# A change to a kernel

A Trainium2 kernel in raw Bass. Each change is traced through the code before it is run; then its result is given, and at the end why.

## The inputs

From the reference program:

~~~python
D_MODEL = 1024
BATCH = 1
SEQ = 512
DEPTH = 1
D_MIX = 2 * D_MODEL
D_ATT = D_MIX // 2
ATT_HEAD_DIM = 64
ATT_HEADS = D_ATT // ATT_HEAD_DIM
ATT_STEPS = 128
DILATIONS = (1, 4, 16)
D_SSM = D_MIX - D_ATT
SSM_HEAD_DIM = 64
SSM_HEADS = D_SSM // SSM_HEAD_DIM
SSM_GROUPS = 2
SSM_STATE = 128
CONV_WIDTH = 4
CHUNK = 128
D_CONV = D_SSM + 2 * SSM_GROUPS * SSM_STATE
D_IN_PROJ = 4 * D_ATT + D_SSM + D_CONV + SSM_HEADS
SPLITS = (D_ATT, 2 * D_ATT, 3 * D_ATT, 4 * D_ATT, 4 * D_ATT + D_SSM, 4 * D_ATT + D_SSM + D_CONV)
NORM_EPS = 1e-5
N_MIXERS = 2
EPS = 1e-6
GDN_QK_HEADS = 8
GDN_V_HEADS = 16
GDN_HEAD_DIM = 128
GDN_CONV = 4
GDN_CHUNK = 64
GDN_QK_W = GDN_QK_HEADS * GDN_HEAD_DIM
GDN_V_W = GDN_V_HEADS * GDN_HEAD_DIM
GDN_CONV_W = 2 * GDN_QK_W + GDN_V_W
GDN_IN = GDN_CONV_W + GDN_V_W + 2 * GDN_V_HEADS
NSA_HEADS = 16
NSA_GROUPS = 4
NSA_HPG = NSA_HEADS // NSA_GROUPS
NSA_HEAD_DIM = 64
NSA_CMP_LEN = 32
NSA_CMP_STRIDE = 16
NSA_SLC_LEN = 64
NSA_TOP_K = 8
def setup_inputs(seed=0):
    out = dict(first_inputs(seed))
    for name, value in second_inputs(seed + 1).items():
        if name != "x":
            out[name + "_2"] = value
    return out
def setup_inputs(seed=0):
    import zlib
    import numpy as np
    out = dict(_drawn_inputs(seed))
    spreads = {}
    factors = {'conv_b': 3.586, 'ada_b_2': 5.19, 'gdn_norm_w_2': 3.151}
    for name, (base, spread) in spreads.items():
        noise = np.random.default_rng([zlib.crc32(name.encode()), seed]).standard_normal(out[name].shape)
        drawn = base * np.exp(spread * noise) if base else spread * noise
        out[name] = jnp.asarray(drawn.astype(out[name].dtype))
    for name, factor in factors.items():
        out[name] = (out[name] * factor).astype(out[name].dtype)
    return out
~~~

## The kernel

This version passes the check below. Parts that the changes do not touch are left out, as marked.

~~~python
from contextlib import ExitStack
import numpy as np
import concourse.bass as bass
from concourse import mybir
F32 = mybir.dt.float32
F32R = mybir.dt.float32r
ALU = mybir.AluOpType
ACT = mybir.ActivationFunctionType
P = 128
SEQ, D_MODEL = 512, 1024
TT = SEQ // P
KT = D_MODEL // P
HALF = KT // 2
# ... lines 14 to 54 left out
    def sb(self, name, shape, dt=F32):
        return self.enter_context(self.nc.sbuf_tensor(f"{self.name}_{name}", shape, dt))
    def psum(self, name, shape, dt=F32):
# ... lines 58 to 76 left out
    def did(self, ins):
        ins.then_inc(self.sem, 1)
        self.n += 1
        return self.n
    def wait(self, n=None):
        self.eng.wait_ge(self.sem, self.base + (self.n if n is None else n))
def three_products(nc, out, w_hi, w_lo, x_hi, x_lo, first, last):
    nc.tensor.matmul(out, w_hi, x_hi, start=first, stop=False, skip_group_check=True)
    nc.tensor.matmul(out, w_hi, x_lo, start=False, stop=False, skip_group_check=True)
    return nc.tensor.matmul(out, w_lo, x_hi, start=False, stop=last, skip_group_check=True)
def build(nc, a):
    ctx = ExitStack()
    with ctx:
        def sb(name, shape, dt=F32, c=ctx):
            return c.enter_context(nc.sbuf_tensor(name, shape, dt))
        masks = sb("masks", [P, 4, P])
        small = sb("small", [P, 16 * 5])
        cond = sb("cond", [P, KT])
        resid = sb("resid", [P, TT, D_MODEL])
        modc = sb("modc", [P, 3 * KT])
        row_f = sb("row_f", [P, TT])
        att_f = sb("att_f", [P, TT])
        wba = sb("wba", [P, KT, 2 * V_HEADS])
        wba_in = ctx.enter_context(nc.semaphore("wba_in"))
        raw = [sb(f"raw{i}", [P, HALF, COLS]) for i in range(2)]
        ahead = [ctx.enter_context(nc.semaphore(f"ahead{i}")) for i in range(2)]
        pool_dmas = [ctx.enter_context(nc.semaphore(f"pool_dma{i}")) for i in range(2)]
        with ExitStack() as first:
            tok = sb("tok", [P, TT, 3 * 1024], c=first)
            with ExitStack() as scans:
                xbc = sb("xbc", [P, CT1, SEQ], c=scans)
                dt = sb("dt", [P, TT, SSM_HEADS], c=scans)
                adt = sb("adt", [P, TT, SSM_HEADS], c=scans)
                with ExitStack() as heads:
                    qk = sb("qk", [P, 16, SEQ], c=heads)
                    projections1(nc, a, ahead, raw, masks, small, cond, resid, qk, tok, xbc, dt, adt)
                    attention(nc, a, resid, raw, masks, cond, qk, tok, pool_dmas)
                ssd(nc, a, ahead, raw, att_f, masks, small, tok, xbc, dt, adt)
            output_projection(nc, a, ahead, wba, wba_in, raw, masks, resid, row_f, tok[:, :, 1024:], a["w_out"], modc)
        with ExitStack() as second:
            z = sb("z", [P, TT, D_Z2], c=second)
            second_mixer(nc, a, ahead, wba, wba_in, raw, masks, resid, row_f, modc, small, z)
# ... lines 119 to 125 left out
class ConvStream:
# ... lines 127 to 150 left out
    def sum_taps(self, dve, b, pair):
        nc = self.nc
        tiles = [2 * pair + j for j in range(2)]
        step, step_of = 6 * pair, {}
        for k in range(CONV):
            for e in tiles:
# ... lines 157 to 163 left out
                else:
                    dve.wait_ge(self.tap_step, b * 12 + step_of[e])
                    ins = nc.vector.scalar_tensor_tensor(out=acc, in0=src, scalar=tap, in1=acc,
# ... lines 167 to 175 left out
        self.nc, self.raw, self.ahead, self.ahead_count = nc, raw, ahead, 16 * projection
        self.hi = [sb(f"w_hi{i}", [P, HALF, COLS], F32R) for i in range(2)]
        self.lo = [sb(f"w_lo{i}", [P, HALF, COLS], F32R) for i in range(2)]
        self.landed = [sem(f"landed{i}") for i in range(2)]
        self.hi_ready = sem("hi_ready")
# ... lines 181 to 183 left out
    def load_ahead(sp, ahead, to, w, order=(0, 1)):
# ... lines 185 to 196 left out
    def rest(self, engine, queue, s, n):
        queue.wait_ge(self.hi_ready, n * 2 + (s + 1))
        engine.tensor_tensor(self.lo[s][:], self.raw[s][:], self.hi[s][:], ALU.subtract)\
            .then_inc(self.lo_ready, 1)
    def wait_unit(self, pe, s, n):
        pe.wait_ge(self.lo_ready, n * 2 + (s + 3))
# ... lines 203 to 232 left out
        self.nc, self.raw, self.bias_row, self.a_log_row, self.dt, self.adt = nc, raw, bias_row, a_log_row, dt, adt
        self.shape = [P, TT, n_heads]
# ... lines 235 to 241 left out
        self.own = own = Own(dve, self.own_s)
# ... lines 243 to 251 left out
        nc, own = self.nc, self.own
# ... lines 253 to 268 left out
        own.did(nc.vector.scalar_tensor_tensor(out=q, in0=q, scalar=1.0, in1=z, op0=ALU.add, op1=ALU.mult))
# ... lines 270 to 272 left out
        own.did(nc.vector.scalar_tensor_tensor(out=self.dt, in0=x, scalar=0.0, in1=q, op0=ALU.max, op1=ALU.add))
# ... lines 274 to 277 left out
def projections1(nc, a, ahead, raw, masks, small, cond, resid, qk, tok, xbc, dt, adt):
    w_in = a["w_in"][0].rearrange("(k p) c -> p k c", p=P)
    xT = a["xT"].rearrange("(k p) t -> p k t", p=P)
    B_QK, B_V, B_X, B_Z = 4, 2, D_CONV1 // COLS, 4
# ... lines 282 to 660 left out
def ssd(nc, a, ahead, raw, att_f, masks, small, tok, xbc, dt, adt):
    ctx = Phase(nc, "ssd")
    with ctx:
        sb, sem = ctx.sb, ctx.sem
        G, GW = SSM_GROUPS, HPG * HD
        ident, upper, below, ones = (masks[:, m, :] for m in (IDENT, UPPER, BELOW, ONES))
        decays = sb("decays", [P, 3, TT, SSM_HEADS])
# ... lines 668 to 670 left out
        E = sb("E", [P, G, HPG, P])
# ... lines 672 to 694 left out
        steps_ok = sem("steps_ok")
# ... lines 696 to 700 left out
        e_ok = sem("e_ok")
# ... lines 702 to 908 left out
def output_projection(nc, a, ahead, wba, wba_in, raw, masks, resid, row_f, tokens, w_out, modc):
    w_v = w_out[0].rearrange("(k p) c -> p k c", p=P)
    w_next = a["gdn_w_in"][0].rearrange("(k p) c -> p k c", p=P)
    MT = 16
    UNITS = MT // HALF
# ... lines 914 to 920 left out
        m_hi = sb("m_hi", [P, MT, SEQ], F32R)
        m_lo = sb("m_lo", [P, MT, SEQ], F32R)
# ... lines 923 to 947 left out
        m_lo_ok = sem("m_lo_ok")
# ... lines 949 to 1021 left out
            def high(e):
                act.wait_ge(turned, e + 1)
                nc.scalar.activation(m_hi[:, e, :], ps_t[:, e % 4, :], ACT.Identity, scale=m_g[:, e:e + 1]).then_inc(m_hi_ok, 1)
# ... lines 1025 to 1074 left out
            def rest(u):
                w.rest(nc.vector, dve, u % 2, u // 2)
            def low(e):
                dve.wait_ge(m_hi_ok, e + 1)
                nc.vector.scalar_tensor_tensor(out=m_lo[:, e, :], in0=ps_t[:, e % 4, :], scalar=m_g[:, e:e + 1],
                                               in1=m_hi[:, e, :], op0=ALU.mult, op1=ALU.subtract).then_inc(m_lo_ok, 1)
# ... lines 1081 to 1139 left out
def second_mixer(nc, a, ahead, wba, wba_in, raw, masks, resid, row_f, modc, small, z):
# ... lines 1141 to 1143 left out
    B_CONV, B_Z, N_BA = D_CONV2 // COLS, D_Z2 // COLS, 2 * V_HEADS
    NB, HB = 2, 4
    ctx = Phase(nc, "mixer2")
    with ctx:
        sb, sem = ctx.sb, ctx.sem
        ident, upper, below, ones = (masks[:, m, :] for m in (IDENT, UPPER, BELOW, ONES))
        flat = lambda t: t.rearrange("p a b -> p (a b)")
        with ExitStack() as last:
            w3 = [last.enter_context(nc.sbuf_tensor(f"mixer2_w3_{n}", [P, HALF, COLS], F32R)) for n in ("hi", "lo")]
# ... lines 1153 to 1160 left out
        decays = sb("decays", [P, 3, TT, V_HEADS])
# ... lines 1162 to 1166 left out
        beta = sb("beta", [P, TT, V_HEADS])
        g = sb("g", [P, TT, V_HEADS])
        cw = sb("cw", [P, D_CONV2 // P, CONV])
        dsel = sb("dsel", [P, 3, 2 * HB, TT])
        gsel = sb("gsel", [P, 2 * HB, TT])
        bsel = sb("bsel", [P, 2 * HB, TT])
# ... lines 1173 to 1178 left out
        nbp = sb("nbp", [P, HB, 2, TT])
# ... lines 1180 to 1183 left out
        half = sb("half", [P, 2, HB * TT])
# ... lines 1185 to 1192 left out
        h_hi, h_lo = Halves(), Halves()
        h_hi.parts.append(sb("ha_hi", [P, HALF, SEQ], F32R))
        h_lo.parts.append(sb("ha_lo", [P, HALF, SEQ], F32R))
        with ExitStack() as early:
            h_hi.parts.append(early.enter_context(nc.sbuf_tensor("mixer2_hb_hi", [P, HALF, SEQ], F32R)))
            h_lo.parts.append(early.enter_context(nc.sbuf_tensor("mixer2_hb_lo", [P, HALF, SEQ], F32R)))
        vr_all = sb("vr", [P, 2, 2, TT, P])
        R = sb("R", [P, 2, P])
# ... lines 1201 to 1209 left out
        C = resid[:].rearrange("p t (m c) -> p (t m) c", c=P)
# ... lines 1211 to 1214 left out
        KKm = space_u[:, 0, 0:4]
# ... lines 1216 to 1219 left out
        steps, E = es[:, 0], es[:, 1]
# ... lines 1221 to 1226 stand in the diff
        diag = space_t[:, 0, 0:D_MODEL]
        scratch = [flat(ktok[:].rearrange("p j c e -> p (j c) e"))[:, D_MODEL * n:D_MODEL * (n + 1)] for n in range(2)]
        ps = ctx.psum("ps", [P, 8, COLS])
        psZp = ps[:, 0:2, :]
        psA, psZ = ps[:, 2:4, :], ps[:, 4:6, :]
# ... lines 1232 to 1250 left out
        zp_made, zp_half, zp_out = sem("zp_made"), sem("zp_half"), sem("zp_out")
# ... lines 1252 to 1255 left out
        sel_ok = sem("sel_ok")
# ... lines 1257 to 1262 left out
        steps_ok = sem("steps_ok")
        seg_made = sem("seg_made")
        e_ok = sem("e_ok")
        c_ok = sem("c_ok")
# ... lines 1267 to 1278 left out
        v_made, v_out, z_made, u_ok2 = (sem(n) for n in ("v_made", "v_out", "z_made", "u_ok2"))
# ... lines 1280 to 1289 left out
        m_turned, m_hi_ok, m_lo_ok = sem("m_turned"), sem("m_hi_ok"), sem("m_lo_ok")
        wo_in = [sem(f"wo_in{r}") for r in range(2)]
        wo_hi = sem("wo_hi")
        wo_lo = [sem(f"wo_lo{s}") for s in range(3)]
        yp_half, yp_made, yp_out = sem("yp_half"), sem("yp_made"), sem("yp_out")
# ... lines 1295 to 1297 left out
        added, sum_ok, factor_ok, last_ok = sem("added"), sem("sum_ok"), sem("factor_ok"), sem("last_ok")
# ... lines 1299 to 1306 stand in the diff
        OUT_LO = [w.lo[0], w.lo[1], w3[1]]
# ... lines 1308 to 1310 left out
        def out_rest(engine, queue, v):
            slot, r = OUT_UNITS[v][:2]
            queue.wait_ge(wo_hi, v + 1)
# ... lines 1314 to 1319 stand in the diff
                for kind in ("V", "Z", "T"):
                    if kind == "T" and lv == 2:
                        continue
                    parts += [(kind, lv, grp) for grp in range(2)]
            return parts
        def expand_group(engine, j, grp, compact, full, done):
            src = compact[:, 8 * j + 4 * grp:8 * j + 4 * grp + 4, :]
# ... lines 1327 to 1331 left out
        def _(sp):
# ... lines 1333 to 1345 left out
            def load_out(v):
                _, r, k, half = OUT_UNITS[v]
# ... lines 1348 to 1434 left out
        def _(pe):
# ... lines 1436 to 1461 left out
            for n in range(B_CONV):
                w.channels(pe, n, n % 2, ps, h_hi, h_lo, banks_free)
            pe.wait_ge(banks_free, B_CONV + 1)
            pe.wait_ge(g_ok, 1)
# ... lines 1466 to 1486 stand in the diff
                if j:
                    pe.wait_ge(sq_ok, at(i, 8, j - 1, 8))
                    pe.wait_ge(tok_out, at(i, 1, j - 1, 1))
                elif i == 0:
                    pe.wait_ge(banks_free, B_CONV + 2)
# ... lines 1492 to 1504 stand in the diff
                        mm = nc.tensor.matmul(psA[:, 1 - x, cols], st[:, slot, 1, cols], st[:, slot, x, cols],
                                              start=True, stop=True)
                mm.then_inc(kk_made, 1)
# ... lines 1508 to 1513 stand in the diff
            def turn_v(i, j):
# ... lines 1515 to 1517 left out
                else:
                    pe.wait_ge(e_ok, at(i, 1, HB - 1, 1))
# ... lines 1520 to 1552 left out
            def chunk_products(i, j, c, fill):
                slot, cols = j % 2, slice(c * P, (c + 1) * P)
# ... lines 1555 to 1568 left out
                    pe.wait_ge(u_ok2, at(i, 6, j, 6))
# ... lines 1570 to 1576 stand in the diff
                if c < TT - 1:
# ... lines 1578 to 1590 left out
            def turn_m(e, bank):
                pe.wait_ge(z_ok, 8 * (e // 2 + 1))
# ... lines 1593 to 1615 stand in the diff
                v = 4 + 2 * half + (k - 8) // HALF
                slot = OUT_UNITS[v][0]
                rows_t = slice(t * P, (t + 1) * P)
# ... lines 1619 to 1627 left out
            def last_fill(n):
# ... lines 1629 to 1633 left out
                if n == 5:
                    pe.wait_ge(wo_lo[0], 3)
                    pe.wait_ge(m_lo_ok, 12)
# ... lines 1637 to 1674 stand in the diff
# ... lines 1675 to 1679 left out
                        elif i == 0:
# ... lines 1681 to 1686 stand in the diff
# ... lines 1687 to 1717 left out
        def _(act):
# ... lines 1719 to 1737 left out
            nc.scalar.activation(beta[:], ba[:, :, 0:V_HEADS], ACT.Exp, scale=-1.0).then_inc(beta_step, 1)
# ... lines 1739 to 1741 left out
            def evacuate_z(u):
# ... lines 1743 to 1753 stand in the diff
# ... lines 1754 to 1765 left out
            def squares(i, j):
                act.wait_ge(turned, at(i, 1, j, 1))
                nc.scalar.activation(ktok[:, j], psW[:], ACT.Copy).then_inc(tok_out, 1)
                act.wait_ge(tok_out, at(i, 1, j, 1))
                for bank, to in ((psO, ssq), (psW, ssk)):
                    for c in range(TT):
                        nc.scalar.activation(bank[:, c, :], bank[:, c, :], ACT.Square, accum_out=to[:, j, c:c + 1])\
                            .then_inc(sq_ok, 1)
# ... lines 1774 to 1784 stand in the diff
                        .then_inc(cc_ok, 1)
            def evacuate(i, j, kind, lv, grp):
                q = 2 * lv + grp + 1
                ms4 = slice(4 * grp, 4 * grp + 4)
                src = psA[:, grp, :].rearrange("p (m c) -> p m c", c=P)
# ... lines 1790 to 1806 left out
            def high(e, bank):
                act.wait_ge(m_turned, e + 1)
                nc.scalar.activation(m_hi[:, e % 8, :], ps[:, bank, :], ACT.Identity, scale=m_g[:, e:e + 1])\
                    .then_inc(m_hi_ok, 1)
            def round_out(v, done, count):
                slot, r = OUT_UNITS[v][:2]
                act.wait_ge(wo_in[r], 16 * out_count(v, 1))
                act.wait_ge(done, count)
                nc.scalar.activation(OUT_HI[slot][:], raw[r][:], ACT.Copy).then_inc(wo_hi, 1)
            def evacuate_y(u):
                n, t = divmod(u, TT)
                act.wait_ge(yp_made, u + 1)
                nc.scalar.activation(partial[:, t, n * COLS:(n + 1) * COLS], psZp[:, u % 2, :], ACT.Copy).then_inc(yp_out, 1)
            def chunk_part(i, j, c, fill):
                if c:
                    act.wait_ge(qs_made, at(i, 3, j, c))
                    act.wait_ge(o_ok, at(i, 4, j, c))
                    for h in range(2):
                        nc.scalar.activation(qt[:, h, :], psO[:, h, :], ACT.Copy,
                                             scale=dsel[:, 0, 2 * j + h, c:c + 1]).then_inc(qt_ok, 1)
# ... lines 1827 to 1830 left out
                elif j:
# ... lines 1832 to 1842 stand in the diff
            evacuate_z(4)
            evacuate_z(5)
# ... lines 1845 to 1874 stand in the diff
                    evacuate_y(0)
                    evacuate_y(1)
# ... lines 1877 to 1898 stand in the diff
# ... lines 1899 to 1906 left out
                        elif n == 1:
                            if i == 0:
# ... lines 1909 to 1914 stand in the diff
                            nc.scalar.activation(row_b[:, b * COLS:(b + 1) * COLS], ps[:, 1, :], ACT.Copy).then_inc(gate_out, 1)
# ... lines 1916 to 1918 left out
            act.wait_ge(heads_out, NB)
# ... lines 1920 to 1930 left out
        def _(pool):
# ... lines 1932 to 1938 left out
            def log_decay_steps(i, j):
                if j:
                    pool.wait_ge(seg_made, at(i, 1, j - 1, 1))
                gs = gsel[:, 2 * j:2 * j + 2, :].rearrange("p h c -> p (h c)")
                nc.gpsimd.tensor_tensor(steps, upper.unsqueeze(1).broadcast_to([P, 8, P]),
                                        gs.unsqueeze(2).broadcast_to([P, 8, P]), ALU.mult).then_inc(steps_ok, 1)
# ... lines 1945 to 1949 left out
            def norm_factor(i, j):
                pool.wait_ge(osq_ok, at(i, 8, j, 8))
                nc.gpsimd.tensor_tensor(ms[:], sums[:, j % 2], qe[:, j, :].unsqueeze(1).broadcast_to([P, 2, TT]),
                                        ALU.add).then_inc(pool_s, 1)
# ... lines 1954 to 1970 stand in the diff
                        for b in range(2):
                            pool.wait_ge(spilled[b], 16 * (B_CONV // 2))
                    nc.gpsimd.tensor_tensor(PT[:, 8 * j:8 * j + 8, :].rearrange("p (h c) e -> p h c e", h=2),
                                            E.rearrange("p (h c) e -> p h c e", h=2),
                                            KQm.unsqueeze(1).broadcast_to([P, 2, TT, P]), ALU.mult).then_inc(pt_ok, 1)
                pool.wait_ge(kss_ok, at(i, 1, HB - 1, 1))
                nc.gpsimd.tensor_tensor(flat(rinv[:]), flat(kss[:]), half[:, 0, :], ALU.pow).then_inc(rinv_ok, 1)
# ... lines 1978 to 1985 stand in the diff
# ... lines 1986 to 1989 left out
                for j in range(HB):
                    if j:
                        norm_factor(i, j - 1)
                    if j + 2 < HB:
                        expand(i, j + 2, Tc, T, tx_ok)
                        pool.wait_ge(w_made, at(i, 4, j, 4))
# ... lines 1996 to 2001 stand in the diff
            for t in range(TT):
# ... lines 2003 to 2005 left out
                pool.wait_ge(pool_s, 2 + NB * HB + t + 1)
                nc.gpsimd.tensor_tensor(row_f[:, t:t + 1], row_f[:, t:t + 1], half[:, 1, 0:1], ALU.pow).then_inc(factor_ok, 1)
        @block.vector
        def _(dve):
# ... lines 2010 to 2040 left out
            for b in range(B_CONV):
# ... lines 2042 to 2045 left out
                if b == 1:
                    soft_steps.finish(dve).then_inc(g_ok, 1)
                    dve.wait_ge(beta_step, 1)
                    nc.vector.tensor_scalar(beta[:], beta[:], 1.0, None, ALU.add).then_inc(beta_step, 1)
                    dve.wait_ge(beta_step, 2)
                    nc.vector.reciprocal(beta[:], beta[:]).then_inc(beta_step, 1)
            def select(i):
                if i == 0:
# ... lines 2054 to 2064 stand in the diff
                dve.wait_ge(sq_ok, at(i, 8, j, 8))
# ... lines 2066 to 2068 left out
                own.wait()
# ... lines 2070 to 2077 left out
                    dve.wait_ge(pt_ok, at(i, 1, j - 1, 1))
# ... lines 2079 to 2091 stand in the diff
                                        ALU.mult).then_inc(scales_ok, 1)
# ... lines 2093 to 2095 left out
            def invert_16(i):
# ... lines 2097 to 2102 left out
                for s in range(15):
                    later, rows_s = slice(s + 1, 16), s + 1
                    shape = [P, 2, 15 - s, rows_s]
# ... lines 2106 to 2116 left out
                for grp in range(2):
                    expand_group(nc.vector, 0, grp, Tc, T, tx_ok)
            def doubled(i, j, kind, lv, grp):
# ... lines 2120 to 2126 stand in the diff
                    level = masks2[:, 2 + lv, :].bitcast(mybir.dt.int32)
                    nc.vector.copy_predicated(U[j % 2][:, 4 * grp:4 * grp + 4, :], level.unsqueeze(1).broadcast_to([P, 4, P]),
                                              psZ[:, grp, :].rearrange("p (m c) -> p m c", c=P)).then_inc(u_ok2, 1)
            def chunk_part(i, j, c, fill):
                slot = j % 2
                if c:
# ... lines 2133 to 2139 stand in the diff
                if c < TT - 1:
# ... lines 2141 to 2168 left out
                    nc.vector.tensor_copy(out, psO[:, 2:4, :]).then_inc(o_ok, 1)
# ... lines 2170 to 2175 stand in the diff
                        zz = z[:, c, at_z:at_z + P]
                        nc.vector.scalar_tensor_tensor(out=zz, in0=O[j % 2][:, h, c, :], scalar=rs[:, j % 2, h, c:c + 1],
                                                       in1=zz, op0=ALU.mult, op1=ALU.mult).then_inc(z_ok, 1)
            def low(e, bank):
                dve.wait_ge(m_hi_ok, e + 1)
# ... lines 2181 to 2205 stand in the diff
                        if parts:
                            if n < len(parts):
                                doubled(i, j + 1, *parts[n])
# ... lines 2209 to 2214 stand in the diff
                                                    modc[:, 2 * KT:].unsqueeze(2).broadcast_to([P, KT, P]), ALU.mult)\
                                .then_inc(gate_in, 1)
                    for c in range(TT):
                        chunk_part(i, j, c, fill)
                        if c == 1 and j:
# ... lines 2220 to 2228 stand in the diff
            for e in (14, 15):
                low(e, 15 - e)
            dve.wait_ge(gate_out, 2)
            dve.wait_ge(x_in, 16)
            dve.wait_ge(yp_out, 2 * TT)
# ... lines 2234 to 2299 left out
~~~

## The check

Each version is built for the chip and then run in the instruction-level simulator with its race detector on. The run must end, and the outputs must be finite and agree with the reference within bounds. A version can fail by a data race, a semaphore race, a deadlock, NaN or inf, wrong values, a read of memory that it has not written, or a refusal by the build. The simulator fills memory that was never written with NaN and refuses most reads of bytes that still belong to an earlier tile.

## Change 1, to the kernel above

~~~diff
--- before.py
+++ after.py
@@ -1221,6 +1221,7 @@
         O = [flat(es[:, s]).rearrange("p (h c e) -> p h c e", h=2, c=TT) for s in range(2)]
         vr = [vr_all[:, s] for s in range(2)]
         vst = flat(raw[1][:])[:, 0:2 * SEQ].rearrange("p (h t) -> p h t", h=2)
+        vr_first = flat(raw[1][:])[:, 2 * SEQ:].rearrange("p (h c e) -> p h c e", h=2, c=TT)
         m_hi, m_lo = h_hi, h_lo
         partial = z[:, :, 0:D_MODEL]
         row_g, row_b = flat(Uc[:]), flat(Tc[:])
@@ -1299,8 +1300,6 @@
         out_s = sem("out_s")
         S_COUNT = (0, 1, 3, 5)
         BY_POOL = (2, 4, 6)
-        PLAN = ("z", "z", "z", "b", "z", "b", "z", "z", "b", "z", "z", "b") + 8 * ("z",)
-        PLAN_Y = ("b", "m", "b", "y", "y", "b", "y", "y", "b", "y", "y", "y", "y")
         OUT_UNITS = ((0, 0, 0, 0), (1, 0, 4, 0), (0, 0, 0, 1), (1, 1, 4, 1),
                      (0, 0, 8, 0), (1, 0, 12, 0), (0, 0, 8, 1), (2, 1, 12, 1))
         OUT_HI = [w.hi[0], w.hi[1], w3[0]]
@@ -1314,6 +1313,8 @@
             engine.tensor_tensor(OUT_LO[slot][:], raw[r][:], OUT_HI[slot][:], ALU.subtract).then_inc(wo_lo[slot], 1)
         def at(i, per_head, j, k):
             return i * (HB * per_head) + (per_head * j + k)
+        def values_of(i, j):
+            return vr[j % 2] if i or j else vr_first
         def doubling_parts(j):
             parts = []
             for lv in range(3):
@@ -1466,21 +1467,26 @@
             for n, mask in enumerate((upper, below, ones)):
                 mm = nc.tensor.matmul(psA[:, 0, n * P:n * P + TT * V_HEADS], mask, flat(g[:]), start=True, stop=True)
             mm.then_inc(sums_ok, 1)
-            def project_z(u):
+            def z_triple(u, half, kk):
                 n, t = divmod(u, TT)
                 rows_t = slice(t * P, (t + 1) * P)
-                if u >= 2:
-                    pe.wait_ge(zp_out, u - 1)
-                for s in range(2):
+                if kk == 0:
+                    if half == 0 and u >= 2:
+                        pe.wait_ge(zp_out, u - 1)
                     if t == 0:
-                        w.wait_unit(pe, s, B_CONV + n)
+                        w.wait_unit(pe, half, B_CONV + n)
+                k = HALF * half + kk
+                mm = three_products(nc, psZp[:, u % 2, :], h_hi[:, k, rows_t], h_lo[:, k, rows_t],
+                                    w.hi[half][:, kk, :], w.lo[half][:, kk, :], k == 0, k == KT - 1)
+                if kk == HALF - 1:
+                    if half:
+                        mm.then_inc(zp_made, 1)
+                    elif t == TT - 1:
+                        mm.then_inc(zp_half, 1)
+            def z_pair(u, half):
+                for v in (u, u + 1):
                     for kk in range(HALF):
-                        k = HALF * s + kk
-                        mm = three_products(nc, psZp[:, u % 2, :], h_hi[:, k, rows_t], h_lo[:, k, rows_t],
-                                            w.hi[s][:, kk, :], w.lo[s][:, kk, :], k == 0, k == KT - 1)
-                    if t == TT - 1 and s == 0:
-                        mm.then_inc(zp_half, 1)
-                mm.then_inc(zp_made, 1)
+                        z_triple(v, half, kk)
             def build(i, j):
                 slot = j % 2
                 pe.wait_ge(st_in[slot], i * 128 + 32 * (j // 2 + 1))
@@ -1492,13 +1498,14 @@
                     pe.wait_ge(decays_ok, 1)
                 else:
                     pe.wait_ge(heads_out, i)
-                    pe.wait_ge(m_lo_ok, 4)
                 for x, bank in enumerate((psO, psW)):
                     for c in range(TT):
                         tr = nc.tensor.transpose(bank[:, c, :], st[:, slot, x, c * P:(c + 1) * P], ident)
                 tr.then_inc(turned, 1)
                 if j:
                     pe.wait_ge(kk_out, at(i, 2, j - 1, 2))
+                elif i:
+                    pe.wait_ge(m_lo_ok, 6)
                 for c in range(TT):
                     cols = slice(c * P, (c + 1) * P)
                     for x in range(2):
@@ -1508,6 +1515,8 @@
                 pe.wait_ge(steps_ok, at(i, 1, j, 1))
                 if j:
                     pe.wait_ge(e_ok, at(i, 1, j - 1, 1))
+                if i and j == 1:
+                    pe.wait_ge(m_lo_ok, 8)
                 for n in range(2):
                     mm = nc.tensor.matmul(psZ[:, n, :], below, flat(steps[:, 4 * n:4 * n + 4, :]), start=True, stop=True)
                 mm.then_inc(seg_made, 1)
@@ -1570,7 +1579,7 @@
                 if c or j or i:
                     pe.wait_ge(w_ok, at(i, 4, j, c))
                 for h in range(2):
-                    rhs = R[:, h, :] if c else vr[slot][:, h, 0, :]
+                    rhs = R[:, h, :] if c else values_of(i, j)[:, h, 0, :]
                     mm = nc.tensor.matmul(psW[:, h, :], U[slot][:, 4 * h + c, :], rhs, start=True, stop=True)
                 mm.then_inc(w_made, 1)
                 fill(4 * c + 1)
@@ -1593,23 +1602,24 @@
                 for t in range(TT):
                     tr = nc.tensor.transpose(ps[:, bank, t * P:(t + 1) * P], z[:, t, e * P:(e + 1) * P], ident)
                 tr.then_inc(m_turned, 1)
-            def project_y(u):
-                n, t = divmod(u, TT)
-                rows_t = slice(t * P, (t + 1) * P)
-                if u >= 2:
-                    pe.wait_ge(yp_out, u - 1)
-                else:
-                    pe.wait_ge(m_lo_ok, 8)
-                for s in range(2):
+            def y_pair(u, half):
+                for v in (u, u + 1):
+                    n, t = divmod(v, TT)
+                    rows_t = slice(t * P, (t + 1) * P)
+                    if half == 0 and v >= 2:
+                        pe.wait_ge(yp_out, v - 1)
+                    if half and v == 0:
+                        pe.wait_ge(m_lo_ok, 8)
                     if t == 0:
-                        pe.wait_ge(wo_lo[s], n + 1)
+                        pe.wait_ge(wo_lo[half], n + 1)
                     for kk in range(HALF):
-                        k = HALF * s + kk
-                        mm = three_products(nc, psZp[:, u % 2, :], m_hi[:, k, rows_t], m_lo[:, k, rows_t],
-                                            w.hi[s][:, kk, :], w.lo[s][:, kk, :], k == 0, k == KT - 1)
-                    if t == TT - 1 and s == 0:
+                        k = HALF * half + kk
+                        mm = three_products(nc, psZp[:, v % 2, :], m_hi[:, k, rows_t], m_lo[:, k, rows_t],
+                                            w.hi[half][:, kk, :], w.lo[half][:, kk, :], k == 0, k == KT - 1)
+                    if half:
+                        mm.then_inc(yp_made, 1)
+                    elif t == TT - 1:
                         mm.then_inc(yp_half, 1)
-                mm.then_inc(yp_made, 1)
             def out_bank(half, t):
                 return (2, 3, 4, 5, 6, 7, 0, 1)[TT * half + t]
             def out_triple(half, k, t):
@@ -1637,38 +1647,50 @@
                 if n >= 5:
                     for k, t in FIRST[n - 5:n - 4]:
                         out_triple(0, k, t)
-            u = j = 0
-            for step in PLAN:
-                if step == "z":
-                    project_z(u)
-                    u += 1
-                else:
-                    build(0, j)
-                    j += 1
-            pe.wait_ge(zp_out, TT * B_Z)
+            z_pair(0, 0)
+            z_pair(0, 1)
+            z_pair(2, 0)
+            build(0, 0)
+            z_pair(2, 1)
+            build(0, 1)
+            z_pair(4, 0)
+            z_pair(4, 1)
+            build(0, 2)
+            z_pair(6, 0)
+            z_pair(6, 1)
+            build(0, 3)
+            for u in (8, 10, 12):
+                z_pair(u, 0)
+                z_pair(u, 1)
             for i in range(NB):
                 if i:
-                    u = j = 0
-                    for step in PLAN_Y:
-                        if step == "m":
-                            for e in (4, 5, 6, 7):
-                                if e >= 6:
-                                    pe.wait_ge(m_lo_ok, e - 1)
-                                turn_m(e, e % 2)
-                        elif step == "y":
-                            project_y(u)
-                            u += 1
-                        else:
-                            build(1, j)
-                            j += 1
-                    pe.wait_ge(yp_out, 2 * TT)
+                    build(1, 0)
+                    y_pair(0, 0)
+                    pe.wait_ge(e_ok, at(1, 1, 0, 1))
+                    turn_m(6, 4)
+                    turn_m(7, 5)
+                    build(1, 1)
+                    y_pair(0, 1)
+                    build(1, 2)
+                    y_pair(2, 0)
+                    build(1, 3)
+                    y_pair(2, 1)
+                    for u in (4, 6):
+                        y_pair(u, 0)
+                        y_pair(u, 1)
                 pe.wait_ge(sq_ok, at(i, 8, HB - 1, 8))
                 pe.wait_ge(tok_out, at(i, 1, HB - 1, 1))
                 pe.wait_ge(kk_out, at(i, 2, HB - 1, 2))
                 pe.wait_ge(pt_ok, at(i, 1, HB - 1, 1))
                 turn_v(i, 0)
-                for kind, lv, grp in doubling_parts(0):
+                for n, (kind, lv, grp) in enumerate(doubling_parts(0)):
                     double(i, 0, kind, lv, grp)
+                    if i == 0:
+                        z_triple(14 + n // HALF % 2, n // KT, n % HALF)
+                if i == 0:
+                    pe.wait_ge(zp_out, TT * B_Z - 1)
+                else:
+                    pe.wait_ge(yp_out, 2 * TT)
                 for j in range(HB):
                     parts = doubling_parts(j + 1) if j + 1 < HB else None
                     def fill(n):
@@ -1681,6 +1703,10 @@
                             if n < 2:
                                 for e in (2 * n, 2 * n + 1):
                                     turn_m(e, 2 + e)
+                            elif n == 10:
+                                pe.wait_ge(m_lo_ok, 2)
+                                turn_m(4, 2)
+                                turn_m(5, 3)
                         else:
                             last_fill(n)
                     for c in range(TT):
@@ -1743,11 +1769,13 @@
                 n, t = divmod(u, TT)
                 act.wait_ge(zp_made, u + 1)
                 nc.scalar.activation(z[:, t, n * COLS:(n + 1) * COLS], psZp[:, u % 2, :], ACT.Silu).then_inc(zp_out, 1)
-            def round_z(n):
-                for s, done in ((0, zp_half), (1, zp_made)):
-                    act.wait_ge(w.landed[s], (B_CONV + n) * 16)
-                    act.wait_ge(done, n if s == 0 else TT * n)
-                    nc.scalar.activation(w.hi[s][:], raw[s][:], ACT.Copy).then_inc(w.hi_ready, 1)
+            def round_z(n, half):
+                act.wait_ge(w.landed[half], (B_CONV + n) * 16)
+                if half:
+                    act.wait_ge(zp_made, TT * n)
+                else:
+                    act.wait_ge(zp_half, n)
+                nc.scalar.activation(w.hi[half][:], raw[half][:], ACT.Copy).then_inc(w.hi_ready, 1)
             for b in range(B_CONV):
                 for s in range(2):
                     w.round(act, s, b + 1)
@@ -1774,11 +1802,11 @@
             def exps(i, j):
                 act.wait_ge(seg_made, at(i, 1, j, 1))
                 if j:
-                    act.wait_ge(c_ok, at(i, 8, j - 1, 8))
+                    act.wait_ge(c_ok, at(i, 1, j - 1, 1))
                     act.wait_ge(pt_ok, at(i, 1, j - 1, 1))
                 nc.scalar.activation(E, psZ[:].rearrange("p n (m c) -> p (n m) c", c=P), ACT.Exp).then_inc(e_ok, 1)
             def compact(i, j):
-                act.wait_ge(c_ok, at(i, 8, j, 8))
+                act.wait_ge(c_ok, at(i, 1, j, 1))
                 for r in range(4):
                     rows_r = slice(32 * r, 32 * r + 32)
                     nc.scalar.activation(Cc[rows_r, 8 * j:8 * j + 8, :], C[rows_r, 8 * j:8 * j + 8, rows_r], ACT.Copy)\
@@ -1832,11 +1860,12 @@
                     out_squares(i, j - 1, TT - 1)
                 fill(4 * c + 2)
                 fill(4 * c + 3)
-            evacuate_z(2)
+            round_z(1, 0)
             squares(0, 0)
             exps(0, 0)
-            round_z(1)
+            evacuate_z(2)
             evacuate_z(3)
+            round_z(1, 1)
             squares(0, 1)
             compact(0, 0)
             exps(0, 1)
@@ -1845,30 +1874,30 @@
             squares(0, 2)
             compact(0, 1)
             exps(0, 2)
+            round_z(2, 0)
             evacuate_z(6)
-            round_z(2)
             evacuate_z(7)
+            round_z(2, 1)
             squares(0, 3)
             compact(0, 2)
             exps(0, 3)
+            compact(0, 3)
             evacuate_z(8)
-            compact(0, 3)
             evacuate_z(9)
+            round_z(3, 0)
             evacuate_z(10)
-            round_z(3)
-            for u in range(11, TT * B_Z):
-                evacuate_z(u)
-            round_out(0, zp_made, TT * B_Z)
+            evacuate_z(11)
+            round_z(3, 1)
+            evacuate_z(12)
+            evacuate_z(13)
             for i in range(NB):
                 if i:
                     act.wait_ge(heads_out, i)
                     squares(1, 0)
-                    for e in (4, 5):
-                        high(e, e % 2)
                     act.wait_ge(z_ok, 8 * HB)
                     exps(1, 0)
                     for e in (6, 7):
-                        high(e, e % 2)
+                        high(e, e - 2)
                     squares(1, 1)
                     compact(1, 0)
                     exps(1, 1)
@@ -1877,22 +1906,26 @@
                     squares(1, 2)
                     compact(1, 1)
                     exps(1, 2)
-                    evacuate_y(2)
                     round_out(2, yp_half, 1)
-                    round_out(3, yp_made, TT)
-                    evacuate_y(3)
                     squares(1, 3)
                     compact(1, 2)
                     exps(1, 3)
+                    compact(1, 3)
+                    evacuate_y(2)
+                    evacuate_y(3)
+                    round_out(3, yp_made, TT)
                     evacuate_y(4)
-                    compact(1, 3)
                     evacuate_y(5)
+                    round_out(4, yp_half, 2)
                     evacuate_y(6)
-                    round_out(4, yp_half, 2)
                     evacuate_y(7)
                 act.wait_ge(scales_ok, i * 3 + 3)
                 for kind, lv, grp in doubling_parts(0):
                     evacuate(i, 0, kind, lv, grp)
+                if i == 0:
+                    evacuate_z(14)
+                    evacuate_z(15)
+                    round_out(0, zp_made, TT * B_Z)
                 for j in range(HB):
                     parts = doubling_parts(j + 1) if j + 1 < HB else None
                     def fill(n):
@@ -1909,6 +1942,9 @@
                                 act.wait_ge(m_g_in, 16)
                             for e in range(8 * i, 8 * i + 4):
                                 high(e, 2 + e % 8)
+                        elif i == 0 and n == 11:
+                            for e in (4, 5):
+                                high(e, e - 2)
                         elif i and n in (3, 5):
                             b = n // 2 - 1
                             act.wait_ge(gate_made, b + 1)
@@ -1954,17 +1990,22 @@
                 pool.wait_ge(pool_s, at(i, 1, j, 3))
                 nc.gpsimd.tensor_tensor(rs[:, j % 2], ms[:],
                                         half[:, 1, 0:2 * TT].rearrange("p (h c) -> p h c", c=TT), ALU.pow).then_inc(rs_ok, 1)
-            for i in range(NB):
+            def begin(i):
                 if i:
                     pool.wait_ge(z_ok, 8 * (HB - 1))
-                pool.wait_ge(sel_ok, i * 3 + 3)
+                    pool.wait_ge(z_made, at(0, 6, HB - 1, 6))
+                pool.wait_ge(sel_ok, i * 3 + 1)
+                log_decay_steps(i, 0)
                 nc.gpsimd.memset(Uf, 0.0).then_inc(eye_ok, 1)
                 pool.wait_ge(eye_ok, i * 2 + 1)
                 nc.gpsimd.memset(Uf.rearrange("p (a b) -> p a b", b=33)[:, :, 0], 1.0).then_inc(eye_ok, 1)
-                log_decay_steps(i, 0)
+            begin(0)
+            for i in range(NB):
                 for j in range(HB):
                     if j + 1 < HB:
                         log_decay_steps(i, j + 1)
+                    if i and j == HB - 1:
+                        out_rest(nc.gpsimd, pool, 3)
                     pool.wait_ge(e_ok, at(i, 1, j, 1))
                     pool.wait_ge(kk_out, at(i, 2, j, 2))
                     if i == 0 and j == 0:
@@ -1978,8 +2019,6 @@
                 if i == 0:
                     for s in range(2):
                         w.rest(nc.gpsimd, pool, s, B_CONV + 3)
-                else:
-                    out_rest(nc.gpsimd, pool, 3)
                 pool.wait_ge(uc_ok, i * 2 + 1)
                 pool.wait_ge(pt_ok, at(i, 1, HB - 1, 1))
                 expand(i, 0, Uc, U[0], ux_ok)
@@ -1996,6 +2035,8 @@
                         expand(i, j + 2, Uc, U[j % 2], ux_ok)
                     if j == 1:
                         out_rest(nc.gpsimd, pool, 4 * i + 1)
+                if i == 0:
+                    begin(1)
                 norm_factor(i, HB - 1)
             for v in (6, 7):
                 out_rest(nc.gpsimd, pool, v)
@@ -2054,11 +2095,14 @@
                     dve.wait_ge(decays_ok, 1)
                     dve.wait_ge(beta_step, 3)
                     dve.wait_ge(conv.conv_done, 4 * B_CONV + 2)
+                else:
+                    dve.wait_ge(steps_ok, HB)
                 heads = slice(i * (2 * HB), (i + 1) * (2 * HB))
-                for to, src in ((dsel[:].rearrange("p n h c -> p n c h"), decays[:, :, :, heads]),
-                                (gsel[:].rearrange("p h c -> p c h"), g[:, :, heads]),
-                                (bsel[:].rearrange("p h c -> p c h"), beta[:, :, heads])):
-                    nc.vector.tensor_copy(to, src).then_inc(sel_ok, 1)
+                nc.vector.tensor_copy(gsel[:].rearrange("p h c -> p c h"), g[:, :, heads]).then_inc(sel_ok, 1)
+                nc.vector.tensor_copy(bsel[:].rearrange("p h c -> p c h"), beta[:, :, heads]).then_inc(sel_ok, 1)
+            def select_decays(i):
+                heads = slice(i * (2 * HB), (i + 1) * (2 * HB))
+                nc.vector.tensor_copy(dsel[:].rearrange("p n h c -> p n c h"), decays[:, :, :, heads]).then_inc(sel_ok, 1)
                 dve.wait_ge(sel_ok, i * 3 + 3)
                 dve.wait_ge(consts_in, 16)
             def scale_kq(i, j):
@@ -2079,13 +2123,13 @@
                 nc.vector.tensor_tensor(KQm, four[:, 1], upper.unsqueeze(1).broadcast_to([P, TT, P]), ALU.mult)\
                     .then_inc(kk_out, 1)
                 dve.wait_ge(kk_out, at(i, 2, j, 2))
+                own.wait()
+                C_j, shape = C[:, 8 * j:8 * j + 8, :].rearrange("p (h c) e -> p h c e", h=2), [P, 2, TT, P]
+                own.did(nc.vector.tensor_tensor(C_j, KKm.unsqueeze(1).broadcast_to(shape),
+                                                nbp[:, j].unsqueeze(3).broadcast_to(shape), ALU.mult))
                 dve.wait_ge(e_ok, at(i, 1, j, 1))
                 own.wait()
-                for h in range(2):
-                    for c in range(TT):
-                        nc.vector.scalar_tensor_tensor(out=C[:, 8 * j + 4 * h + c, :], in0=E[:, 4 * h + c, :],
-                                                       scalar=nbp[:, j, h, c:c + 1], in1=KKm[:, c, :],
-                                                       op0=ALU.mult, op1=ALU.mult).then_inc(c_ok, 1)
+                nc.vector.tensor_tensor(C_j, C_j, E.rearrange("p (h c) e -> p h c e", h=2), ALU.mult).then_inc(c_ok, 1)
             def factors(i):
                 nc.vector.tensor_scalar(qe[:], ssq[:], EPS2, P * EPS2, ALU.add, ALU.mult).then_inc(scales_ok, 1)
                 nc.vector.tensor_tensor(wsc[:], nbp[:], sign[:].unsqueeze(1).unsqueeze(1).broadcast_to([P, HB, 2, TT]),
@@ -2120,7 +2164,7 @@
                 if kind == "V" and lv == 0:
                     dve.wait_ge(vt_made, at(i, 1, j, 1))
                     dve.wait_ge(rinv_ok, i + 1)
-                    nc.vector.tensor_tensor(vr[j % 2][:, grp], psZ[:, grp, :].rearrange("p (c e) -> p c e", e=P),
+                    nc.vector.tensor_tensor(values_of(i, j)[:, grp], psZ[:, grp, :].rearrange("p (c e) -> p c e", e=P),
                                             rinv[:, j, :].unsqueeze(2).broadcast_to([P, TT, P]), ALU.mult).then_inc(vr_ok, 1)
                 elif kind == "Z":
                     dve.wait_ge(z_made, at(i, 6, j, 2 * lv + grp + 1))
@@ -2133,7 +2177,7 @@
                     dve.wait_ge(ks_made, at(i, 3, j, c))
                     for h in range(2):
                         nc.vector.scalar_tensor_tensor(out=R[:, h, :], in0=psK[:, h, :],
-                                                       scalar=dsel[:, 0, 2 * j + h, c:c + 1], in1=vr[slot][:, h, c, :],
+                                                       scalar=dsel[:, 0, 2 * j + h, c:c + 1], in1=values_of(i, j)[:, h, c, :],
                                                        op0=ALU.mult, op1=ALU.subtract).then_inc(r_ok, 1)
                 fill(4 * c)
                 dve.wait_ge(w_made, at(i, 4, j, c + 1))
@@ -2170,6 +2214,8 @@
                 fill(4 * c + 3)
             def finish(i, j):
                 dve.wait_ge(rs_ok, at(i, 1, j, 1))
+                if i == 0 and j == 0:
+                    dve.wait_ge(zp_out, TT * B_Z)
                 for h in range(2):
                     for c in range(TT):
                         at_z = i * (2 * HB * P) + (2 * j + h) * P
@@ -2181,25 +2227,27 @@
                 nc.vector.scalar_tensor_tensor(out=m_lo[:, e % 8, :], in0=ps[:, bank, :], scalar=m_g[:, e:e + 1],
                                                in1=m_hi[:, e % 8, :], op0=ALU.mult, op1=ALU.subtract).then_inc(m_lo_ok, 1)
             def heads_of(i):
-                select(i)
-                if i:
-                    for e in (4, 5):
-                        low(e, e % 2)
+                if i == 0:
+                    select(0)
+                select_decays(i)
                 for j in range(HB):
+                    if i == 0 and j == 0:
+                        w.rest(nc.vector, dve, 0, B_CONV + 1)
+                    if i == 0 and j == 3:
+                        for s in range(2):
+                            w.rest(nc.vector, dve, s, B_CONV + 2)
+                    if i and j == 3:
+                        out_rest(nc.vector, dve, 2)
                     scale_kq(i, j)
+                    if i == 0 and j == 0:
+                        w.rest(nc.vector, dve, 1, B_CONV + 1)
                     if i and j == 0:
                         for e in (6, 7):
-                            low(e, e % 2)
-                    if i == 0 and j in (0, 2):
-                        for s in range(2):
-                            w.rest(nc.vector, dve, s, B_CONV + 1 + j // 2)
-                    if i and j == 2:
-                        out_rest(nc.vector, dve, 2)
+                            low(e, e - 2)
                 factors(i)
                 invert_16(i)
                 for kind, lv, grp in doubling_parts(0):
                     doubled(i, 0, kind, lv, grp)
-                dve.wait_ge(zp_out, TT * B_Z)
                 for j in range(HB):
                     parts = doubling_parts(j + 1) if j + 1 < HB else None
                     def fill(n):
@@ -2209,6 +2257,8 @@
                         elif n == 2:
                             for e in range(8 * i, 8 * i + 4):
                                 low(e, 2 + e % 8)
+                        elif i == 0 and n == 5:
+                            select(1)
                         elif i and n == 0:
                             nc.vector.tensor_tensor(diag.rearrange("p (k c) -> p k c", c=P),
                                                     ident.unsqueeze(1).broadcast_to([P, KT, P]),
@@ -2220,9 +2270,8 @@
                             finish(i, j - 1)
                 dve.wait_ge(o_ok, at(i, 4, HB - 1, 4))
                 dve.sem_inc(heads_out, 1)
-                if i:
-                    for e in (12, 13):
-                        low(e, 13 - e)
+                for e in (12, 13) if i else (4, 5):
+                    low(e, 13 - e if i else e - 2)
                 finish(i, HB - 1)
             for i in range(NB):
                 heads_of(i)
~~~

### Trace

1. The hunks in order:
 - `vr_first` is a new view of `raw[1]`, and `values_of` selects it for i = j = 0. PLAN tables go.
 - PE: `z_triple`/`z_pair` replace `project_z`. `build` changes its `m_lo_ok` waits. `y_pair` replaces `project_y`. Units 14 and 15 interleave with `doubling_parts(0)`, followed by `zp_out >= 15`. `turn_m` of 4..7 moves to banks 2..5.
 - ACT: `round_z` is split by half, `c_ok` counts 1 per head, evacuations are reordered, `high(4)`, `high(5)` come at fill 11.
 - Pool: `begin(i)` is hoisted, and `out_rest(3)` moves before j = 3.
 - DVE: `select` is split, C takes two whole-tile ops, rests move, the `zp_out` wait moves into `finish`, and lows move.

2. `vr_first`: `raw[1]` holds 4*512 = 2048 columns. `vst` takes 0:1024 and `vr_first` 1024:2048, viewed as 2*4*128 = 1024, so they are disjoint. DVE writes it after `vt_made` 1, whose transposes read `vst`. The store of `vst` into `raw[1]` must itself follow the last weight half there (SP lines left out). Readers are PE's first W product and DVE's R steps, both of head 0. `OUT_UNITS` puts only v = 3 and 7 in r = 1, so the next load there comes after the group's `vst` uses. Closed as far as printed.

3. Why that view exists: `vr_all` and `R` are allocated after `early` closes, so they can lie over `hb_hi` and `hb_lo` (8 KiB each). Does an overlapped z product still read `hb`? Units 14 and 15 read k = 4..7 at n = 8..15. Head 1's `vr[1]` is written after `vt_made` 2, and its transposes follow those matmuls on PE; the Trainium skill's TensorE page says matmuls complete in program order. R is written after `ks_made`, later still. The target of ACT's `evacuate` is left out; the printed lines do not place it in this region.

4. Triples: `doubling_parts` gives 6 V + 6 Z + 4 T = 16 parts. n = 0..3 is unit 14 half 0, 4..7 unit 15 half 0, 8..11 unit 14 half 1, 12..15 unit 15 half 1. Each unit has kk 0..3 per half, so k = 0 starts and k = 7 stops. The waits `zp_out` 13 and 14 are met by ACT's `evacuate_z(12)` and `(13)` before it doubles. The units hold banks 0 and 1, doubling banks 2..5, so accumulation is not disturbed.

5. Does `zp_out >= 15` leave bank 1 unread when chunk work starts? Count 15 covers unit 14, bank 0. In the last head of group 1, fills 3 and 5 copy a gate product from `ps[:, 1, :]` while chunks 0 and 1 run and later chunks follow. Chunk products therefore do not live in bank 1 there. Bank 0 is the one protected. `finish(0, 0)` waits for 16 before touching z. Suspicion closes by that use, although the bank names in lines 1232 on are left out.

6. Weight chain: after `z_pair(2, 0)`, unit 3 half 0 raises `zp_half` to 1; ACT `round_z(1, 0)` runs, then DVE's rest s = 0, then `scale_kq(0, 0)`. PE issues `build(0, 0)` next, so the squares and exps come. `z_pair(2, 1)` gives `zp_made` 4, round half 1, DVE rest s = 1. Middle: `round_z(2, ...)` needs `zp_half` 2 and `zp_made` 8, both from `z_pair(6, ...)`, before `build(0, 3)`; DVE rests before `scale_kq(0, 3)`. Last: `round_z(3, 1)` needs 12, from `z_pair(10, 1)`; Pool rests after j = 3. The hi and lo overwrites follow completed matmuls. No cycle.

7. C: KKm is broadcast to [P,2,4,P] and `nbp[:, j]` along the last dim; shapes agree, all in SBUF on DVE. The first product is followed by `own.did`, then `own.wait()` before the in-place multiply, which the Trainium skill's VectorE page makes necessary for a same-engine read-after-write. `c_ok` rises once per head, and both printed waiters use `at(i, 1, ...)`. The first write now precedes `e_ok`; in group 0 `select(0)` waits `conv.conv_done` before it, and in group 1 the earlier readers ended before `heads_out`.

8. Selection: `select(1)` waits `steps_ok` 4, so all four readers of gsel have finished. `sel_ok` becomes 4 and 5; `begin(1)` needs 4. `steps` is `es[:, 0]`, the same bytes as `O[0]`. Head 2 is its last user, and `z_ok >= 24` closes that. Head 3 uses `O[1]`, the bytes of E; `exps(1, 0)` waits `z_ok` 32. The memset of Uf follows `z_made` 24. `begin(1)` precedes `norm_factor(0, 3)`, but its waits need only `finish(0, 2)` and fill 5, both reachable.

9. Turns 4 and 5 at fill 10: `z_ok` 24 comes from finish after chunk 1 of head 3. Banks 2 and 3 are freed by `m_lo_ok` 2, that is low(0) and low(1). ACT's `high(4)`, `high(5)` at fill 11 write the first half of `hb_hi`. If `vr_all` starts there, that is 4 KiB, exactly `vr[0]`; head 3 reads `vr[1]`. low(4) and low(5) can cover R, but come after `o_ok` of head 3. Closed.

10. `build(1, 0)` waits `m_lo_ok` 6, which covers banks 2..5, before psA. `turn_m(6, 4)` and `(7, 5)` follow `e_ok`, so psZ was read. `build(1, 1)` waits `m_lo_ok` 8 before reusing it. ACT runs `high(6)`, `high(7)` after `exps(1, 0)`, and DVE the lows after `scale_kq(1, 0)`, neither needing `build(1, 1)`. `y_pair(0, 0)` needs m tiles 0..3, within the 6.

11. Deadlock at the end of group 1's builds: Pool's `out_rest(3)` waits `wo_hi` 4. ACT reaches it after `compact(1, 3)`, `evacuate_y(3)` and `yp_made` 4. `compact(1, 3)` needs DVE's `scale_kq(1, 3)`, which waits `pt_ok` of head 2 only. `steps_ok` for head 3 was issued at j = 2. `out_rest(2)` on DVE needs `yp_half` 1 from `y_pair(2, 0)`, before `build(1, 3)`. No cycle. The later y pairs raise `yp_half` 2 and `yp_made` 8, and PE waits `yp_out` 8 before `turn_v(1, 0)`, so `vr[0]` over m tiles 4 and 5 is safe.

12. No fault has been found on the printed lines. The riskiest new access is ACT's `high(4)`, `high(5)` into memory that may be shared with `vr`; `turn_m`'s `z_ok` wait and the use of `vr[1]` by head 3 close it. What remains open is the target of `evacuate` and the unprinted banks. The forecast is a pass.

Verdict before the run: it passes the check (chance of passing: 76 in 100).

### Result

The version passed the check.

## Why change 1 passed

A near version read memory that it had not written, or went out of bounds:

~~~text
RuntimeError: Attempt to read data for sbuf tensor mixer2_hb_hi (id: 123) accessed memory that's potentially conflicting with
  - mixer2_vr (line 56, 
~~~

From that version to this one:

~~~diff
--- before.py
+++ after.py
@@ -1222,4 +1222,5 @@
         vr = [vr_all[:, s] for s in range(2)]
         vst = flat(raw[1][:])[:, 0:2 * SEQ].rearrange("p (h t) -> p h t", h=2)
+        vr_first = flat(raw[1][:])[:, 2 * SEQ:].rearrange("p (h c e) -> p h c e", h=2, c=TT)
         m_hi, m_lo = h_hi, h_lo
         partial = z[:, :, 0:D_MODEL]
@@ -1313,4 +1314,6 @@
         def at(i, per_head, j, k):
             return i * (HB * per_head) + (per_head * j + k)
+        def values_of(i, j):
+            return vr[j % 2] if i or j else vr_first
         def doubling_parts(j):
             parts = []
@@ -1577,5 +1580,5 @@
                     pe.wait_ge(w_ok, at(i, 4, j, c))
                 for h in range(2):
-                    rhs = R[:, h, :] if c else vr[slot][:, h, 0, :]
+                    rhs = R[:, h, :] if c else values_of(i, j)[:, h, 0, :]
                     mm = nc.tensor.matmul(psW[:, h, :], U[slot][:, 4 * h + c, :], rhs, start=True, stop=True)
                 mm.then_inc(w_made, 1)
@@ -2162,5 +2165,5 @@
                     dve.wait_ge(vt_made, at(i, 1, j, 1))
                     dve.wait_ge(rinv_ok, i + 1)
-                    nc.vector.tensor_tensor(vr[j % 2][:, grp], psZ[:, grp, :].rearrange("p (c e) -> p c e", e=P),
+                    nc.vector.tensor_tensor(values_of(i, j)[:, grp], psZ[:, grp, :].rearrange("p (c e) -> p c e", e=P),
                                             rinv[:, j, :].unsqueeze(2).broadcast_to([P, TT, P]), ALU.mult).then_inc(vr_ok, 1)
                 elif kind == "Z":
@@ -2175,5 +2178,5 @@
                     for h in range(2):
                         nc.vector.scalar_tensor_tensor(out=R[:, h, :], in0=psK[:, h, :],
-                                                       scalar=dsel[:, 0, 2 * j + h, c:c + 1], in1=vr[slot][:, h, c, :],
+                                                       scalar=dsel[:, 0, 2 * j + h, c:c + 1], in1=values_of(i, j)[:, h, c, :],
                                                        op0=ALU.mult, op1=ALU.subtract).then_inc(r_ok, 1)
                 fill(4 * c)
@@ -2212,4 +2215,6 @@
             def finish(i, j):
                 dve.wait_ge(rs_ok, at(i, 1, j, 1))
+                if i == 0 and j == 0:
+                    dve.wait_ge(zp_out, TT * B_Z)
                 for h in range(2):
                     for c in range(TT):
~~~

`vr_all` and `R` are allocated after `early` closes, so they lie over `mixer2_hb_hi`/`mixer2_hb_lo`. Units 14 and 15 now run between `double(i, 0, ...)` calls, and their half 1 (n = 8..15) still reads `h_hi`/`h_lo` k = 4..7, which are the `hb` parts. DVE's `doubled(0, 0, "V", 0, grp)` writes head 0's values in that same stretch.

The near version wrote them to `vr[j % 2]`, that is `vr[0]`. Its message names a read of `mixer2_hb_hi` that conflicts with `mixer2_vr`. The reader is likely one of those PE products.

Here `return vr[j % 2] if i or j else vr_first` moves the write and both printed readers (`rhs` and the `in1` of the R step) to columns 1024:2048 of `raw[1]`, beside `vst` in 0:1024. The first write under `vr` is head 1's. By the code it follows `vt_made` 2, whose transposes PE issues after the last triple.

The deciding rule comes from the message: once a later tensor has been written over a tensor's bytes, a matmul may not read them through that tensor until it is written there again. The `zp_out` wait added to `finish` does not bear on this pair. How long the half of `raw[1]` stays free rests on SP lines left out, which the pass supports.

On a chip. No chip run of this version is shown, and a pass in the simulator leaves that open.

The trace in hindsight. Steps 2 and 3 decided it: the overlay of `vr` on `hb`, triples n = 8..15 still reading `hb`, and `vr_first` disjoint from `vst`.

Step 8 is false in "its waits need only `finish(0, 2)` and fill 5": `begin(1)` also waits `z_made` 24, which the same step had named, and Pool's own `eye_ok` 3. All are reachable, so its finding stands.

Step 11 is false in "PE waits `yp_out` 8 before `turn_v(1, 0)`": the new code puts `pe.wait_ge(yp_out, 2 * TT)` after `turn_v(i, 0)` and the whole `doubling_parts(0)` loop. The reuse of `vr[0]` is ordered all the same, because DVE writes it after `vt_made` 5, whose transposes PE issues after `y_pair(6, 1)`, the last reader of m tiles 4 and 5.

Step 2's lifetime of the `raw[1]` half rested on left-out SP lines. Step 5's bank placing was an inference from the gate copies. The targets of `evacuate` in step 3 and the placement in step 9 were also not printed. For the simulator, the pass settles these.

To carry over. When work that reads a buffer is moved later, past the first write to a tensor allocated over the same bytes, check that write and every reader of its replacement buffer, and that the next write to the overlay follows the moved work's last read.
